# Moving two gate-decay tiles to a phase-local pool, deepening the FFN weight staging, and rescheduling the activation transposes between FFN blocks

A Trainium2 kernel in Tile, reviewed for correctness before it was run.

## The reference

~~~python
import jax, jax.numpy as jnp
from jax import lax
import numpy as np
D_MODEL = 2048
BATCH = 1
SEQ = 256
DEPTH = 1
GLA_HEADS = 4
GLA_DK = D_MODEL // 16
GLA_DV = D_MODEL // 8
GLA_GATE_RANK = 16
GLA_GATE_TAU = 16.0
GLA_CHUNK = 64
CONV_WIDTH = 4
NSA_HEADS = 8
NSA_KV_HEADS = 2
NSA_GROUP = NSA_HEADS // NSA_KV_HEADS
NSA_HEAD_DIM = 128
CMP_BLOCK = 32
CMP_STRIDE = 16
CMP_HIDDEN = 128
SEL_BLOCK = 64
SEL_TOPK = 16
WINDOW = 512
Q_BLOCK = 128
D_FF = -(-8 * D_MODEL // (3 * 256)) * 256
EPS = 1e-6
NEG = -1e30
GLA_QK = GLA_HEADS * GLA_DK
GLA_VW = GLA_HEADS * GLA_DV
GLA_QKV = 2 * GLA_QK + GLA_VW
NSA_QW = NSA_HEADS * NSA_HEAD_DIM
NSA_KVW = NSA_KV_HEADS * NSA_HEAD_DIM
MIX_WIDTH = GLA_VW + NSA_QW
PROJ_SIZES = (GLA_QKV, GLA_GATE_RANK, GLA_VW, NSA_QW, NSA_KVW, NSA_KVW, NSA_KVW, NSA_KVW, NSA_KVW, NSA_KVW, 3 * NSA_HEADS)
PROJ_WIDTH = sum(PROJ_SIZES)
kernel_name = 'hybrid_gla_nsa_block'
def rms_norm(u, g):
    uf = u.astype(jnp.float32)
    y = uf * lax.rsqrt(jnp.mean(uf * uf, axis=-1, keepdims=True) + EPS)
    return (y * g.astype(jnp.float32)).astype(u.dtype)
def causal_short_conv(u, w):
    s = u.shape[1]
    up = jnp.pad(u, ((0, 0), (CONV_WIDTH - 1, 0), (0, 0)))
    return sum(up[:, i:i + s] * w[i] for i in range(CONV_WIDTH))
def gla_mixer(q, k, v, gate_lr, out_gate, gate_w2, gate_b, norm_g):
    b_, s, _ = q.shape
    h, c = GLA_HEADS, GLA_CHUNK
    n_chunks = s // c
    log_a = jax.nn.log_sigmoid((gate_lr @ gate_w2 + gate_b).astype(jnp.float32)) / GLA_GATE_TAU
    def chunks(u, d):
        return u.reshape(b_, n_chunks, c, h, d).transpose(1, 0, 3, 2, 4)
    qc = chunks(q.astype(jnp.float32) * GLA_DK ** -0.5, GLA_DK)
    kc = chunks(k.astype(jnp.float32), GLA_DK)
    vc = chunks(v.astype(jnp.float32), GLA_DV)
    gc = chunks(log_a, GLA_DK)
    causal = jnp.tril(jnp.ones((c, c), dtype=bool))[:, :, None]
    def step(state, inp):
        qi, ki, vi, gi = inp
        b = jnp.cumsum(gi, axis=2)
        o_inter = jnp.einsum('bhtd,bhde->bhte', qi * jnp.exp(b), state)
        decay = jnp.exp(jnp.where(causal, b[:, :, :, None, :] - b[:, :, None, :, :], -jnp.inf))
        scores = jnp.einsum('bhtd,bhsd,bhtsd->bhts', qi, ki, decay)
        o_intra = jnp.einsum('bhts,bhse->bhte', scores, vi)
        b_last = b[:, :, -1:, :]
        state = (jnp.exp(b_last[:, :, 0, :])[..., None] * state
                 + jnp.einsum('bhsd,bhse->bhde', ki * jnp.exp(b_last - b), vi))
        return state, o_inter + o_intra
    state0 = jnp.zeros((b_, h, GLA_DK, GLA_DV), jnp.float32)
    _, o = lax.scan(step, state0, (qc, kc, vc, gc))
    o = o.transpose(1, 0, 3, 2, 4).reshape(b_, s, h, GLA_DV)
    o = rms_norm(o, norm_g) * jax.nn.silu(out_gate.astype(jnp.float32)).reshape(b_, s, h, GLA_DV)
    return o.reshape(b_, s, GLA_VW).astype(q.dtype)
def nsa_mixer(q, kc_raw, vc_raw, ks_raw, vs_raw, kw_raw, vw_raw, gate_logits,
              q_g, kc_g, ks_g, kw_g, k_pos, k_w1, k_w2, v_pos, v_w1, v_w2):
    b_, s, _ = q.shape
    hk, g, dh = NSA_KV_HEADS, NSA_GROUP, NSA_HEAD_DIM
    n_cmp = (s - CMP_BLOCK) // CMP_STRIDE + 1
    n_sel_blocks = s // SEL_BLOCK
    n_sel = min(SEL_TOPK, n_sel_blocks)
    scale = dh ** -0.5
    def heads(u, n):
        return u.reshape(b_, s, n, dh).transpose(0, 2, 1, 3)
    qh = rms_norm(heads(q, NSA_HEADS), q_g).reshape(b_, hk, g, s, dh)
    cmp_idx = jnp.arange(n_cmp)[:, None] * CMP_STRIDE + jnp.arange(CMP_BLOCK)[None, :]
    def compress(u, pos, w1, w2):
        blocks = u[:, :, cmp_idx] + pos
        flat = blocks.reshape(b_, hk, n_cmp, CMP_BLOCK * dh)
        return jax.nn.silu(flat @ w1) @ w2
    k_cmp = rms_norm(compress(heads(kc_raw, hk), k_pos, k_w1, k_w2), kc_g)
    v_cmp = compress(heads(vc_raw, hk), v_pos, v_w1, v_w2)
    cmp_end = jnp.arange(n_cmp) * CMP_STRIDE + CMP_BLOCK - 1
    c_start = jnp.arange(n_cmp)[:, None] * CMP_STRIDE
    s_start = jnp.arange(n_sel_blocks)[None, :] * SEL_BLOCK
    overlap = jnp.clip(jnp.minimum(c_start + CMP_BLOCK, s_start + SEL_BLOCK)
                       - jnp.maximum(c_start, s_start), 0, None).astype(jnp.float32) / CMP_STRIDE
    k_sel = rms_norm(heads(ks_raw, hk), ks_g).reshape(b_, hk, n_sel_blocks, SEL_BLOCK, dh)
    v_sel = heads(vs_raw, hk).reshape(b_, hk, n_sel_blocks, SEL_BLOCK, dh)
    win_pad = ((0, 0), (0, 0), (WINDOW, 0), (0, 0))
    k_win = jnp.pad(rms_norm(heads(kw_raw, hk), kw_g), win_pad)
    v_win = jnp.pad(heads(vw_raw, hk), win_pad)
    gates = jax.nn.sigmoid(gate_logits.astype(jnp.float32)).reshape(b_, s, hk, g, 3).transpose(0, 2, 3, 1, 4)
    gather_blocks = jax.vmap(jax.vmap(lambda blk, ix: blk[ix]))
    sel_offsets = jnp.arange(SEL_BLOCK)
    win_offsets = jnp.arange(WINDOW + Q_BLOCK)
    sel_ids = jnp.arange(n_sel_blocks)
    def query_block(s0):
        t = s0 + jnp.arange(Q_BLOCK)
        qb = lax.dynamic_slice_in_dim(qh, s0, Q_BLOCK, axis=3)
        sc = jnp.einsum('bhgqd,bhnd->bhgqn', qb, k_cmp).astype(jnp.float32) * scale
        mc = cmp_end[None, :] <= t[:, None]
        pc = jax.nn.softmax(jnp.where(mc, sc, NEG), axis=-1) * mc
        o_cmp = jnp.einsum('bhgqn,bhnd->bhgqd', pc.astype(v_cmp.dtype), v_cmp)
        imp = jnp.einsum('bhgqn,nj->bhqj', pc, overlap)
        jt = (t // SEL_BLOCK)[:, None]
        forced = (sel_ids == 0) | (sel_ids == jt) | (sel_ids == jt - 1)
        imp = jnp.where(sel_ids > jt, -jnp.inf, jnp.where(forced, jnp.inf, imp))
        _, idx = lax.top_k(imp, n_sel)
        ks = gather_blocks(k_sel, idx).reshape(b_, hk, Q_BLOCK, n_sel * SEL_BLOCK, dh)
        vs = gather_blocks(v_sel, idx).reshape(b_, hk, Q_BLOCK, n_sel * SEL_BLOCK, dh)
        kpos = (idx[..., None] * SEL_BLOCK + sel_offsets).reshape(b_, hk, Q_BLOCK, n_sel * SEL_BLOCK)
        ms = (kpos <= t[:, None])[:, :, None]
        ss = jnp.einsum('bhgqd,bhqkd->bhgqk', qb, ks).astype(jnp.float32) * scale
        ps = jax.nn.softmax(jnp.where(ms, ss, NEG), axis=-1)
        o_sel = jnp.einsum('bhgqk,bhqkd->bhgqd', ps.astype(vs.dtype), vs)
        kwb = lax.dynamic_slice_in_dim(k_win, s0, WINDOW + Q_BLOCK, axis=2)
        vwb = lax.dynamic_slice_in_dim(v_win, s0, WINDOW + Q_BLOCK, axis=2)
        wpos = s0 - WINDOW + win_offsets
        dist = t[:, None] - wpos[None, :]
        mw = (wpos[None, :] >= 0) & (dist >= 0) & (dist < WINDOW)
        sw = jnp.einsum('bhgqd,bhkd->bhgqk', qb, kwb).astype(jnp.float32) * scale
        pw = jax.nn.softmax(jnp.where(mw, sw, NEG), axis=-1)
        o_win = jnp.einsum('bhgqk,bhkd->bhgqd', pw.astype(vwb.dtype), vwb)
        gb = lax.dynamic_slice_in_dim(gates, s0, Q_BLOCK, axis=3)
        return gb[..., 0:1] * o_cmp + gb[..., 1:2] * o_sel + gb[..., 2:3] * o_win
    n_blocks = s // Q_BLOCK
    out = lax.map(query_block, jnp.arange(n_blocks) * Q_BLOCK)
    out = out.transpose(1, 0, 4, 2, 3, 5).reshape(b_, s, NSA_QW)
    return out.astype(q.dtype)
def hybrid_layer(x, attn_norm_g, w_in, gla_conv_w, gla_gate_w2, gla_gate_b, gla_norm_g,
                 nsa_q_norm_g, nsa_kc_norm_g, nsa_ks_norm_g, nsa_kw_norm_g,
                 cmp_k_pos, cmp_k_w1, cmp_k_w2, cmp_v_pos, cmp_v_w1, cmp_v_w2,
                 w_out, ffn_norm_g, w_gate, w_up, w_down):
    n = rms_norm(x, attn_norm_g)
    proj = n @ w_in
    offsets = np.cumsum(PROJ_SIZES)[:-1].tolist()
    (g_qkv, g_lr, g_out, nq, kc, vc, ks, vs, kw, vw, ng) = jnp.split(proj, offsets, axis=-1)
    g_qkv = jax.nn.silu(causal_short_conv(g_qkv, gla_conv_w))
    gq, gk, gv = jnp.split(g_qkv, [GLA_QK, 2 * GLA_QK], axis=-1)
    gla_out = gla_mixer(gq, gk, gv, g_lr, g_out, gla_gate_w2, gla_gate_b, gla_norm_g)
    nsa_out = nsa_mixer(nq, kc, vc, ks, vs, kw, vw, ng,
                        nsa_q_norm_g, nsa_kc_norm_g, nsa_ks_norm_g, nsa_kw_norm_g,
                        cmp_k_pos, cmp_k_w1, cmp_k_w2, cmp_v_pos, cmp_v_w1, cmp_v_w2)
    h = x + jnp.concatenate([gla_out, nsa_out], axis=-1) @ w_out
    m = rms_norm(h, ffn_norm_g)
    return h + (jax.nn.silu(m @ w_gate) * (m @ w_up)) @ w_down
def setup_inputs(seed: int = 0) -> dict:
    key = jax.random.key(seed)
    ks = jax.random.split(key, 22)
    def dense(k, shape, fan_in):
        return jax.random.normal(k, shape, jnp.float32) * fan_in ** -0.5
    def gain(k, d):
        return 1.0 + 0.02 * jax.random.normal(k, (DEPTH, d), jnp.float32)
    dh = NSA_HEAD_DIM
    return {
        'x': jax.random.normal(ks[0], (BATCH, SEQ, D_MODEL), jnp.float32),
        'attn_norm_g': gain(ks[1], D_MODEL),
        'w_in': dense(ks[2], (DEPTH, D_MODEL, PROJ_WIDTH), D_MODEL),
        'gla_conv_w': dense(ks[3], (DEPTH, CONV_WIDTH, GLA_QKV), CONV_WIDTH),
        'gla_gate_w2': dense(ks[4], (DEPTH, GLA_GATE_RANK, GLA_QK), GLA_GATE_RANK),
        'gla_gate_b': 0.02 * jax.random.normal(ks[5], (DEPTH, GLA_QK), jnp.float32),
        'gla_norm_g': gain(ks[6], GLA_DV),
        'nsa_q_norm_g': gain(ks[7], dh),
        'nsa_kc_norm_g': gain(ks[8], dh),
        'nsa_ks_norm_g': gain(ks[9], dh),
        'nsa_kw_norm_g': gain(ks[10], dh),
        'cmp_k_pos': 0.1 * jax.random.normal(ks[11], (DEPTH, CMP_BLOCK, dh), jnp.float32),
        'cmp_k_w1': dense(ks[12], (DEPTH, CMP_BLOCK * dh, CMP_HIDDEN), CMP_BLOCK * dh),
        'cmp_k_w2': dense(ks[13], (DEPTH, CMP_HIDDEN, dh), CMP_HIDDEN),
        'cmp_v_pos': 0.1 * jax.random.normal(ks[14], (DEPTH, CMP_BLOCK, dh), jnp.float32),
        'cmp_v_w1': dense(ks[15], (DEPTH, CMP_BLOCK * dh, CMP_HIDDEN), CMP_BLOCK * dh),
        'cmp_v_w2': dense(ks[16], (DEPTH, CMP_HIDDEN, dh), CMP_HIDDEN),
        'w_out': dense(ks[17], (DEPTH, MIX_WIDTH, D_MODEL), MIX_WIDTH),
        'ffn_norm_g': gain(ks[18], D_MODEL),
        'w_gate': dense(ks[19], (DEPTH, D_MODEL, D_FF), D_MODEL),
        'w_up': dense(ks[20], (DEPTH, D_MODEL, D_FF), D_MODEL),
        'w_down': dense(ks[21], (DEPTH, D_FF, D_MODEL), D_FF),
    }
def reference(x, attn_norm_g, w_in, gla_conv_w, gla_gate_w2, gla_gate_b, gla_norm_g,
              nsa_q_norm_g, nsa_kc_norm_g, nsa_ks_norm_g, nsa_kw_norm_g,
              cmp_k_pos, cmp_k_w1, cmp_k_w2, cmp_v_pos, cmp_v_w1, cmp_v_w2,
              w_out, ffn_norm_g, w_gate, w_up, w_down):
    for l in range(DEPTH):
        x = hybrid_layer(x, attn_norm_g[l], w_in[l], gla_conv_w[l], gla_gate_w2[l], gla_gate_b[l],
                         gla_norm_g[l], nsa_q_norm_g[l], nsa_kc_norm_g[l], nsa_ks_norm_g[l],
                         nsa_kw_norm_g[l], cmp_k_pos[l], cmp_k_w1[l], cmp_k_w2[l], cmp_v_pos[l],
                         cmp_v_w1[l], cmp_v_w2[l], w_out[l], ffn_norm_g[l], w_gate[l], w_up[l],
                         w_down[l])
    return x
_drawn_inputs = setup_inputs
def setup_inputs(seed=0):
    import zlib
    import numpy as np
    out = dict(_drawn_inputs(seed))
    spreads = {}
    factors = {'attn_norm_g': 4.508,
     'gla_gate_w2': 4.034,
     'gla_gate_b': 187.674,
     'gla_norm_g': 6.426,
     'nsa_q_norm_g': 8.0,
     'nsa_kc_norm_g': 200.0,
     'nsa_ks_norm_g': 8.0,
     'nsa_kw_norm_g': 8.0,
     'cmp_k_pos': 8.0,
     'ffn_norm_g': 13.061,
     'cmp_v_pos': 8.0}
    for name, (base, spread) in spreads.items():
        noise = np.random.default_rng([zlib.crc32(name.encode()), seed]).standard_normal(out[name].shape)
        drawn = base * np.exp(spread * noise) if base else spread * noise
        out[name] = __import__('jax').numpy.asarray(drawn.astype(out[name].dtype))
    for name, factor in factors.items():
        out[name] = (out[name] * factor).astype(out[name].dtype)
    return out
~~~

## The kernel before

This version deadlocked:

~~~text
DeadlockException: Deadlock detected!
Tile fadd_946_5524 (needed by I-5525, InstDMACopy from kernel.py::825) is waiting for a slot of tag 'fadd' of pool 'fs' (bufs=1); all of that tag's slots are held by fadd_924_5404.
Tile f2_899_5202 (needed by I-5206, InstTensorTensor from kernel.py::899) is waiting for a slot of tag 'f2' of pool 'fs' (bufs=4); all of that tag's slots are held by f2_820_4695, f2_821_4696, f2_897_5200, f2_898_5201.
Tile ftwo_923_5375 (needed by I-5376, InstActivation from kernel.py::482) is waiting for a slot of tag 'ftwo' of pool 'fp' (bufs=4); all of that tag's slots are held by ftwo_903_5214, ftwo_913_5274, ftwo_915_5305, ftwo_921_5344.
Tile fraw_941_5487 (needed by I-5488, InstDMACopy from kernel.py::817) is waiting for a slot of tag 'fraw' of pool 'fr' (bufs=3); all of that tag's slots are held by fraw_922_5373, fraw_925_5408, fraw_936_5450.
If the tiles on a line above must be live at the same time, raise bufs= for their tag or give some of them another tag.
  line 1000, in kernel: with _tile.TileContext(nc) as tc:
~~~

Parts that the change does not touch are left out, as marked.

~~~python
from contextlib import ExitStack, nullcontext
import concourse.bass as bass
import concourse.tile as tile
from concourse import mybir
from concourse._compat import with_exitstack
from concourse.masks import make_identity
F32 = mybir.dt.float32
F32R = mybir.dt.float32r
BF16 = mybir.dt.bfloat16
AF = mybir.ActivationFunctionType
ALU = mybir.AluOpType
AX = mybir.AxisListType
P = 128
S = 256
NT = S // P
D = 2048
KT = D // P
DFF = 5632
FB = 512
NFB = DFF // FB
EPS = 1e-6
NEG = -1e30
ISQ = 128.0 ** -0.5
NCMP = 15
TAU = 16.0
WARM = (3, 2, 1)
LINE = 256
LEVELS = (0, 1, 2, 4, 8, 16, 32, 64)
NLEV = len(LEVELS)
C_LR, C_GO, C_NQ, C_KC, C_KS, C_KW, C_NG = 2048, 2064, 3088, 4112, 4624, 5136, 5648
@with_exitstack
def kernel_body(
    ctx: ExitStack, tc: tile.TileContext, x, attn_norm_g, w_in, conv_w, gate_w2, gate_b, gla_norm_g,
    q_g, kc_g, ks_g, kw_g, k_pos, k_w1, k_w2, v_pos, v_w1, v_w2, w_out, ffn_norm_g, w_gate, w_up, w_down,
    out,
):
    nc = tc.nc
    act, mm = nc.scalar.activation, nc.tensor.matmul
    TT, TS, STT = nc.vector.tensor_tensor, nc.vector.tensor_scalar, nc.vector.scalar_tensor_tensor
    kp = ctx.enter_context(tc.tile_pool(name="kp", bufs=1))
    gp = ctx.enter_context(tc.tile_pool(name="gp", bufs=1))
    pp = ctx.enter_context(tc.tile_pool(name="pp", bufs=8, space=bass.MemoryType.PSUM))
    cp = tc.alloc_tile_pool(name="cp", bufs=1)
    s1p = tc.alloc_tile_pool(name="s1p", bufs=1)
    s2p = tc.alloc_tile_pool(name="s2p", bufs=1)
    wp = tc.alloc_tile_pool(name="wp", bufs=2)
    n_tiles = [0]
    def slot(pool, tag, bufs, align=None):
        def f(shape, dt=F32):
            n_tiles[0] += 1
            return pool.tile([P] + list(shape), dt, tag=tag, bufs=bufs, name=f"{tag}_{n_tiles[0]}", align_bytes=align)
        return f
    g4, g2, g1, small = slot(gp, "g4", 23, LINE), slot(s2p, "g2", 13), slot(s1p, "g1", 7), slot(s1p, "sm", 12)
    def bank():
        n_tiles[0] += 1
        return pp.tile([P, 512], F32, tag="bank", name=f"bank_{n_tiles[0]}")
    def behind(op):
        return tc.issue_after(op.ins) if op is not None else nullcontext()
    def f32(t):
        return t.bitcast(F32)
    urgent, later = [], []
    def side():
        for queue in (urgent, later):
            while queue:
                try:
                    next(queue[0])
                    return
                except StopIteration:
                    queue.pop(0)
    def drain(queue):
        while queue:
            for _ in queue.pop(0):
                pass
    def drive(mains, pace):
        credit = 0.0
        for m in mains:
            for units in m:
                credit += units
                while credit >= pace:
                    side()
                    credit -= pace
    last = {}
    def weight(tag, nk, w, bufs, dt=F32R):
        n_tiles[0] += 1
        if tag == "raw":
            t = wp.tile([P, 4 * 536], dt, tag=tag, bufs=bufs, name=f"{tag}_{n_tiles[0]}")
            return t[:, :nk * w].rearrange("p (k w) -> p k w", w=w)
        line = LINE // 4
        t = wp.tile([P, 2, 9 * line], dt, tag=tag, bufs=bufs, name=f"{tag}_{n_tiles[0]}", align_bytes=LINE)
        return t[:, :nk, :w]
    def load(src, nk, w):
        r = weight("raw", nk, w, 3, F32)
        last["dma"] = nc.sync.dma_start(r, src)
        return r
    def split(r, nk, w, k0=0, fine=False):
        res = []
        for k in range(k0, nk, 2):
            h, o = weight("hi", 2, w, 4), weight("lo", 2, w, 4)
            for i, n in ((0, 1), (1, 1)) if fine else ((0, 2),):
                act(h[:, i:i + n], r[:, k + i:k + i + n], AF.Copy)
                TT(o[:, i:i + n], r[:, k + i:k + i + n], f32(h[:, i:i + n]), ALU.subtract)
# ... lines 102 to 106 left out
    NQ = 4
    def load_x(q):
        xt = g4([NT, 512])
        nc.sync.dma_start(xt, xv[:, :, q * 512:(q + 1) * 512])
        return xt
# ... lines 112 to 124 left out
    W0 = 528
    rows0, rows, rows2 = g1([P]), g1([P]), g1([P])
    w2b = cp.tile([17, 512], F32, name="w2b")
    gng = cp.tile([P, 256], F32, name="gng")
    cw2 = cp.tile([P, 2, P], F32, name="cw2")
    nc.sync.dma_start(rows0[0:16, :], attn_norm_g.rearrange("o (c p) -> (o c) p", p=P))
    x_sb, first = [g4([NT, 512])], [weight("raw", 4, W0, 3, F32)]
    for c in range(2):
        k = slice(2 * c, 2 * c + 2)
        nc.sync.dma_start(x_sb[0][:, :, c * 256:(c + 1) * 256], xv[:, :, c * 256:(c + 1) * 256])
        nc.sync.dma_start(first[0][:, k], wi[2 * c * P:(2 * c + 2) * P, C_LR:C_LR + W0].rearrange("(k p) w -> p k w", p=P))
    x_sb.append(load_x(1))
    first.append(fetch(wi, 4, 4, C_LR, W0))
    x_sb += [load_x(2), load_x(3)]
    warm = g1([2, P])
    nc.vector.memset(warm, 0.0)
    act(g1([P]), warm[:, 0, :], AF.Silu)
    wb = bank()
    def warm_up(n):
# ... lines 144 to 146 left out
    ident = kp.tile([P, P], F32, name="ident")
    make_identity(nc, ident)
    mhalf = kp.tile([P, 16], F32, name="mhalf")
# ... lines 150 to 154 left out
    cols = kp.tile([P, 164], F32, name="cols")
# ... lines 156 to 161 left out
    kgain = cp.tile([P, 3], F32, name="kgain")
    def cols_rest():
# ... lines 164 to 173 left out
        nc.vector.tensor_copy(cols[:, 16:36], pc[:, P:P + 20])
        TS(kgain, gains[:, 1:4], gains[:, 0:1], None, ALU.mult)
        TS(gng, gng, ISQ, None, ALU.mult)
    def flip(src, q, gcol, hi, lo):
        for pair in range(2):
# ... lines 179 to 184 left out
            for part in range(2):
                for j in range(2):
                    k = 2 * pair + j
                    g, v = gcol[:, 4 * q + k:4 * q + k + 1], p[:, j * S:(j + 1) * S]
                    if part == 0:
                        last["a"] = act(hi[:, k, :], v, AF.Copy, scale=g)
                    else:
                        STT(lo[:, k, :], v, g, f32(hi[:, k, :]), ALU.mult, ALU.subtract)
    def squares(src, q, ss):
        for t in range(NT):
            junk = g2([512])
            act(junk, src[:, t, :], AF.Square, accum_out=ss[:, t, q:q + 1])
    def rms(out, ss):
        ms = small([NT])
        nc.vector.tensor_reduce(ms, ss, AX.X, ALU.add)
        TS(ms, ms, 1.0 / D, EPS, ALU.mult, ALU.add)
        rsqrt_(out, ms)
    def chunk(banks, xh, xl, ws, first_, end, parts=((0, 512),), t_first=False, onto=False):
# ... lines 203 to 205 left out
        for k, t in order:
            wh, wl = ws[k]
            for i, (a, m) in enumerate(((xh, wh), (xh, wl), (xl, wh))):
                for (off, w), bk in zip(parts, banks):
                    last["mm"] = mm(
                        bk[t], a[:, k, t * P:(t + 1) * P], m[:, off:off + w],
                        start=(first_ and k == 0 and i == 0), stop=(end and k == 3 and i == 2), skip_group_check=onto)
                yield 2
    n_h, n_l = [], []
    def proj(c0, evac, parts=((0, 512),), start=None):
        w = parts[-1][0] + parts[-1][1]
        banks = [[bank()[:, :pw] for _ in range(NT)] for _, pw in parts]
        ws = start(0) if start else None
        for q in range(NQ):
            if not start:
                ws = split(fetch(wi, 4 * q, 4, c0, w), 4, w)
            for i, u in enumerate(chunk(banks, n_h[q], n_l[q], ws, q == 0, q == 3, parts)):
                yield u
                if start and i == 6 and q < 3:
                    with behind(last["mm"] if q == 0 else None):
                        nxt = start(q + 1)
            if start and q < 3:
                ws = nxt
        evac(banks)
    ssx = cp.tile([P, NT, NQ], F32, name="ssx")
    rx = cp.tile([P, NT], F32, name="rx")
    rx2 = cp.tile([P, NT], F32, name="rx2")
    def first_chunk(q):
        hi, lo = g4([4, S], F32R), g4([4, S], F32R)
        n_h.append(hi)
        n_l.append(lo)
        r = first[q] if q < 2 else fetch(wi, 4 * q, 4, C_LR, W0)
        turn = flip(x_sb[q], q, ag, hi, lo)
        next(turn)
# ... lines 240 to 243 left out
        next(turn)
        with behind(have_cols if q == 0 else None), behind(last["a"]):
            res = split(r, 2, W0, fine=q == 0)
        for _ in turn:
# ... lines 248 to 254 left out
        if q == 3:
            rms(rx, ssx)
            TT(rx2, rx, rx, ALU.mult)
            urgent.append(cols_rest())
        return res
    lrT = cp.tile([17, S], F32, name="lrT")
    nc.gpsimd.memset(lrT, 1.0)
    gout = [g4([NT, 512]) for _ in range(2)]
    def ev_go(b):
        def f(banks):
            if b == 0:
                lr = small([NT, 16])
                for t in range(NT):
                    TS(lr[:, t, :], banks[0][t][:, 0:16], rx[:, t:t + 1], None, ALU.mult)
            for t in range(NT):
                at = 0
                for bk in banks:
                    src = bk[t][:, 16:] if b == 0 and at == 0 else bk[t]
                    n = src.shape[1]
                    act(gout[b][:, t, at:at + n], src, AF.Silu, scale=rx[:, t:t + 1])
                    at += n
            if b == 0:
                later.append(gla_gate(lr))
        return f
    lmask = cp.tile([P, NLEV, P], F32, name="lmask")
    cneg = cp.tile([P, 2, P], BF16, name="cneg")
    identb = cp.tile([P, P], BF16, name="identb")
    mneg = cp.tile([P, NT, NCMP], F32, name="mneg")
    mone = cp.tile([P, NT, NCMP], F32, name="mone")
    def affine(ap, pattern, base, cm, fill=0.0):
        nc.gpsimd.affine_select(
            out=ap, in_=ap, pattern=pattern, compare_op=ALU.is_ge, fill=fill, base=base, channel_multiplier=cm)
    def constants():
        nc.gpsimd.memset(lmask, 1.0)
        for li, l in enumerate(LEVELS):
            if l == 0:
                affine(lmask[:, li, :], [[-1, P]], 0, 1)
                affine(lmask[:, li, :], [[1, P]], 0, -1)
                continue
            nb = P // (2 * l)
            v = lmask[:, li, :].rearrange("p (b h i) -> p b h i", h=2, i=l)
            nc.gpsimd.memset(v[:, :, 0, :], 0.0)
            affine(v[:, :, 1, :], [[-2 * l, nb], [0, l]], 0, 1)
            affine(v[:, :, 1, :], [[2 * l, nb], [0, l]], l - 1, -1)
        cnegf = g1([2, P])
        nc.gpsimd.memset(cnegf, 0.0)
        affine(cnegf, [[0, 2], [-1, P]], 0, 1, NEG)
        nc.vector.tensor_copy(cneg, cnegf)
        nc.vector.tensor_copy(identb, ident)
        nc.gpsimd.memset(mneg, 0.0)
        affine(mneg, [[P, NT], [-16, NCMP]], -31, 1, NEG)
        nc.gpsimd.memset(mone, 1.0)
        affine(mone, [[P, NT], [-16, NCMP]], -31, 1, 0.0)
    dec = {}
    def gla_gate(lr):
        dec["f"], dec["r"] = g4([4, S]), g4([4, S])
        nc.gpsimd.memset(dec["r"], 0.0)
        for _ in range(20):
            yield
        p = bank()
        for t in range(NT):
            transpose(p[:16, t * P:(t + 1) * P], lr[:, t, :])
        nc.vector.tensor_copy(lrT[:16, :], p[:16, :S])
        for _ in range(24):
            yield
        z, pz = dec["f"], []
        for i in range(2):
            pz.append(bank())
            for h in range(2):
                c = (2 * i + h) * P
                mm(pz[i][:, h * S:(h + 1) * S], w2b[:, c:c + P], lrT, start=True, stop=True)
                yield
        for i in range(2):
            act(z[:, 2 * i:2 * i + 2, :], pz[i], AF.Abs)
        yield
        act(z, z, AF.Exp, scale=-1.0)
        for _ in range(4):
            yield
        act(z, z, AF.Ln, bias=1.0)
        for i in range(2):
            zi = z[:, 2 * i:2 * i + 2, :]
            STT(zi, pz[i].rearrange("p (h s) -> p h s", h=2), 0.0, zi, ALU.min, ALU.subtract)
        yield
    qT, kT = g4([4, S]), g4([4, S])
    v_sb = [g4([1024]) for _ in range(NT)]
    def turn_pair(src, pair):
        p = bank()
        for j in range(2):
            for t in range(NT):
                c = (2 * pair + j) * P
                transpose(p[:, j * S + t * P:j * S + (t + 1) * P], src[:, t, c:c + P])
            yield
        return p.rearrange("p (j s) -> p j s", j=2)
    def scaled(banks):
        u = g4([NT, 512])
        for t in range(NT):
            act(u[:, t, :], banks[0][t], AF.Copy, scale=rx[:, t:t + 1])
        return u
    def conv(u, ct, dst):
        for _ in range(8):
            yield
        for pair in range(2):
            ps = yield from turn_pair(u, pair)
            y = g2([2, S])
            for c in range(2):
                ch = ct + 2 * pair + c
                TS(y[:, c, :], ps[:, c, :], cw[:, 3, ch:ch + 1], None, ALU.mult)
                for i in range(1, 4):
                    STT(y[:, c, i:], ps[:, c, :S - i], cw[:, 3 - i, ch:ch + 1], y[:, c, i:], ALU.mult, ALU.add)
            yield from dst(pair, y)
    def ev_conv(ct, dst):
        def f(banks):
            urgent.append(conv(scaled(banks), ct, dst))
        return f
    def to_qk(dst):
# ... lines 370 to 388 left out
    def gla_decay(hp):
        e = dec[hp] = {}
        hs = slice(2 * hp, 2 * hp + 2)
        def cut(a, l):
            return a.rearrange("p h (n r i) -> p (h n) r i", r=2, i=l)
        f_, r_, q_, k_ = (a[:, hs, :] for a in (dec["f"], dec["r"], qT, kT))
        for l in LEVELS[1:]:
            e[l] = g2([2, S])
            f, r, q, k, ev = (cut(a, l) for a in (f_, r_, q_, k_, e[l]))
            n = f.shape[1]
# ... lines 399 to 405 left out
            if l > 1:
                TT(ev[:, :, 0, :], ev[:, :, 0, :], k[:, :, 0, :], ALU.mult)
            else:
                nc.vector.tensor_copy(ev[:, :, 0, :], k[:, :, 0, :])
            TT(ev[:, :, 1, :], ev[:, :, 1, :], q[:, :, 1, :], ALU.mult)
            yield
            yield
        off = e["off"] = g2([2, S])
        for b, (a, m) in enumerate(((r_, k_), (f_, q_))):
            tb = slice(b * P, (b + 1) * P)
# ... lines 416 to 418 left out
    def gla_scores(h, b, res):
        tb = slice(b * P, (b + 1) * P)
        e, sc = dec[h // 2], g1([P])
        nc.gpsimd.memset(sc, 0.0)
        for part in (LEVELS[4:], LEVELS[:4]):
            p, at = bank(), 0
            todo = []
            for l in part:
                if l == 0:
                    u, w, o, n = kT[:, h, tb], qT[:, h, tb], p[:, at:at + P], P
                    todo.append((sc, lmask[:, 0, :], o))
                else:
                    u = e[l][:, h % 2, tb]
                    w, so, mk = (a.rearrange("p (n r i) -> p n r i", r=2, i=l)[:, :, 1, :]
                                 for a in (u, sc, lmask[:, LEVELS.index(l), :]))
                    o, n = p[:, at:at + P // 2].rearrange("p (n i) -> p n i", i=l), P // 2
                    todo.append((so, mk, o))
                mm(o, u, w, start=True, stop=True)
                at += n
                yield
            for t in todo:
                nc.vector.copy_predicated(t[0], t[1].bitcast(mybir.dt.uint32), t[2])
        res["s"] = sc
    def gla_out(h, r0, r1):
        pof = bank()
        off = dec[h // 2]["off"][:, h % 2, :]
        mm(pof[:, 0:P], off[:, 0:P], off[:, P:], start=True, stop=True)
        yield
        sof = g1([P])
        act(sof, pof[:, 0:P], AF.Copy)
        ve = slice(h * 256, (h + 1) * 256)
# ... lines 450 to 455 left out
        yield
        ss = small([NT])
        for t in range(NT):
            junk = g1([256])
            act(junk, po[:, t * 256:(t + 1) * 256], AF.Square, accum_out=ss[:, t:t + 1])
        ro = small([NT])
        TS(ro, ss, ISQ * ISQ / 256, EPS, ALU.mult, ALU.add)
        rsqrt_(ro, ro)
        y = g2([NT, 256])
        gv = slice((h % 2) * 256, (h % 2 + 1) * 256)
        for t in range(NT):
            STT(y[:, t, :], po[:, t * 256:(t + 1) * 256], ro[:, t:t + 1], gng, ALU.mult, ALU.mult)
            TT(y[:, t, :], y[:, t, :], gout[h // 2][:, t, gv], ALU.mult)
        urgent.append(gla_turn(h, y))
    def gla_turn(h, y):
        for _ in range(20):
            yield
        if h % 2 == 0:
            m_h[h // 2], m_l[h // 2] = g4([4, S], F32R), g4([4, S], F32R)
        p = bank()
        for j in range(2):
# ... lines 477 to 514 left out
    def ev_kv(br):
        def f(banks):
# ... lines 517 to 519 left out
            if br == 1:
                gate = st["gate"] = cp.tile([P, NT, 24], F32, name="gate")
# ... lines 522 to 560 left out
    kcm = cp.tile([P, 2 * NCMP], F32, name="kcm")
    vcm = [cp.tile([P, 2, P], F32R, name=f"vcm{i}") for i in range(2)]
# ... lines 563 to 618 left out
    def ev_nq(kv):
        def f(banks):
# ... lines 621 to 627 left out
            s_ = sc[kv] = cp.tile([P, NT, 4], F32, name=f"sc{kv}")
            for t in range(NT):
                TS(s_[:, t, :], ss[:, t, :], rx2[:, t:t + 1], 1.0 / 128, ALU.mult, ALU.mult)
            TS(s_, s_, EPS, None, ALU.add)
            rsqrt_(s_.rearrange("p t h -> p (t h)"), s_.rearrange("p t h -> p (t h)"))
            for t in range(NT):
                TS(s_[:, t, :], s_[:, t, :], rx[:, t:t + 1], ISQ, ALU.mult, ALU.mult)
            urgent.append(turn_q(kv, q))
        return f
    def turn_q(kv, q):
        for _ in range(11):
            yield
        qf, qh, ql = g4([4, S]), g4([4, S], F32R), g4([4, S], F32R)
        for pair in range(2):
            js = slice(2 * pair, 2 * pair + 2)
# ... lines 643 to 646 left out
    def nsa_scores(kv, t, res):
# ... lines 648 to 651 left out
        gv = st["gate"][:, t, 12 * kv:12 * kv + 12].rearrange("p (h b) -> p b h", b=3)
        pr = [g4([2, 2, ns]) for _ in range(2)] if t else [g4([4, 2, ns])]
        pr = [pr[j // 2][:, j % 2] if t else pr[0][:, j] for j in range(4)]
        mxs, nb, sums = small([4, 2]), small([4, 2]), small([4, 2])
        pc_ = bank()
        for j in range(4):
# ... lines 658 to 668 left out
            for b in range(2):
                act(pr[j][:, b, :], sv[:, b, :], AF.Exp, bias=nb[:, j, b:b + 1], scale=scv[:, j:j + 1],
                    accum_out=sums[:, j, b:b + 1])
        cpad = g2([4, P])
        nc.gpsimd.memset(cpad, 0.0)
        c = cpad[:, :, :NCMP]
        TT(c, pc_[:, :4 * NCMP].rearrange("p (h n) -> p h n", h=4), scv.unsqueeze(2).to_broadcast([P, 4, NCMP]), ALU.mult)
        TT(c, c, mneg[:, t, :].unsqueeze(1).to_broadcast([P, 4, NCMP]), ALU.add)
        mx = small([4])
        nc.vector.tensor_reduce(mx, c, AX.X, ALU.max)
        TT(c, c, mx.unsqueeze(2).to_broadcast([P, 4, NCMP]), ALU.subtract)
        act(c, c, AF.Exp)
        sm = small([4])
        nc.vector.tensor_reduce(sm, c, AX.X, ALU.add)
        nc.vector.reciprocal(sm, sm)
        TT(sm, sm, gv[:, 0, :], ALU.mult)
        TT(c, c, mone[:, t, :].unsqueeze(1).to_broadcast([P, 4, NCMP]), ALU.mult)
        TT(c, c, sm.unsqueeze(2).to_broadcast([P, 4, NCMP]), ALU.mult)
        rs = small([4, 2])
        nc.vector.reciprocal(rs, sums)
        TT(rs, rs, gv[:, 1:3, :].rearrange("p b h -> p h b"), ALU.mult)
        for j in range(4):
            for b in range(2):
                TS(pr[j][:, b, :], pr[j][:, b, :], rs[:, j, b:b + 1], None, ALU.mult)
        res.update(pr=pr, c=cpad)
    def nsa_out(kv, t, res):
        pr, c, tb = res["pr"], res["c"], slice(t * P, (t + 1) * P)
        if t == 0:
            m_h[2 + kv], m_l[2 + kv] = g4([4, S], F32R), g4([4, S], F32R)
        todo = [None] + [(b, s_) for b in range(2) for s_ in range(t + 1)]
        pts = []
        def turn(i):
            pt = bank()
            for j in range(4):
                src = pr[j][:, todo[i][0], todo[i][1] * P:(todo[i][1] + 1) * P] if i else c[:, j, :]
                transpose(pt[:, j * P:(j + 1) * P], src)
                if j % 2:
                    yield
            pts.append((g2([512], F32R), g2([512], F32R)))
            in_parts(*pts[i], pt)
        po = bank()
        yield from turn(0)
        for i, at in enumerate(todo):
            if i + 1 < len(todo):
                yield from turn(i + 1)
            vh, vl = (st[v][:, at[0], at[1], kv * P:(kv + 1) * P] for v in ("vh", "vl")) if i else (v[:, kv, :] for v in vcm)
            for j, (v, p) in enumerate(((vh, pts[i][0]), (vh, pts[i][1]), (vl, pts[i][0]))):
                mm(po, v, p, start=(i == 0 and j == 0), stop=(i == len(todo) - 1 and j == 2))
                yield
        put_mix(2 + kv, slice(0, 4), tb, po.rearrange("p (j s) -> p j s", j=4))
    def nsa_mix():
        tiles = [(kv, t) for kv in range(2) for t in range(NT)]
        res = {u: {} for u in tiles}
        def ready(u):
            while u[0] not in nq:
                yield
        for i, u in enumerate(tiles):
# ... lines 726 to 734 left out
    ssh = kp.tile([P, NT, NQ], F32, name="ssh")
    hscale, hback = kp.tile([P, NT], F32, name="hscale"), kp.tile([P, NT], F32, name="hback")
    def w_out_half(half):
        for n in range(4):
# ... lines 739 to 745 left out
            if half:
                hi, lo = g4([4, S], F32R), g4([4, S], F32R)
                hT_h.append(hi)
                hT_l.append(lo)
                urgent.append(turn_h(n, hi, lo))
    SEVENS = [(0, 2, 4), (0, 2, 4, 5)] + [(0, 1, 2, 3, 4, 5, 6)] * 9
    ADDED = [(), ()] + [(0, 3, 6)] * 9
    EARLY = (0, 2, 4, 5)
    LATE = {0: (1, 3, 6)}
    OLD = (1, 3)
    ORDERS = [OLD + (0, 5, 2, 4, 6, 7), (0, 1, 2, 3, 4, 6, 5, 7)] + [(0, 1, 2, 3, 4, 5, 6, 7)] * 9
    forms = {}
    turned = set()
    def pair_forms(pair, v):
        f = g2([4, P])
        forms[pair] = None
        a0, a1, b0, b1 = v[:, 0, :P], v[:, 0, P:], v[:, 1, :P], v[:, 1, P:]
        TT(f[:, 0], b1, a1, ALU.subtract)
        TT(f[:, 1], f[:, 0], b0, ALU.subtract)
        TT(f[:, 2], b0, b1, ALU.subtract)
        TT(f[:, 3], a0, f[:, 1], ALU.add)
        r = forms[pair] = g4([2, 4, P], F32R)
        in_parts(r[:, 0], r[:, 1], f)
    def turn_h(n, hi, lo):
        for _ in range(4 if n < 3 else 0):
            yield
        squares(h_sb[n], n, ssh)
        if n == 0:
            TS(hback, ssh[:, :, 0], 1.0 / 512, EPS, ALU.mult, ALU.add)
            rsqrt_(hscale, hback)
            TT(hback, hback, hscale, ALU.mult)
        hs = g4([NT, 512])
        for t in range(NT):
            act(hs[:, t, :], h_sb[n][:, t, :], AF.Copy, scale=hscale[:, t:t + 1])
        for pair in range(2):
            p = bank()
            for j in range(2):
                k = 2 * pair + j
                for t in range(NT):
                    transpose(p[:, j * S + t * P:j * S + (t + 1) * P], hs[:, t, k * P:(k + 1) * P])
                yield
            v = g2([2, S])
            for j in range(2):
                k = 2 * pair + j
                g = fg[:, 4 * n + k:4 * n + k + 1]
                act(v[:, j, :], p[:, j * S:(j + 1) * S], AF.Copy, scale=g)
            ks = slice(2 * pair, 2 * pair + 2)
            in_parts(hi[:, ks, :], lo[:, ks, :], v)
            turned.update((4 * n + 2 * pair, 4 * n + 2 * pair + 1))
            if 2 * n + pair in EARLY:
                pair_forms(2 * n + pair, v)
    def late_forms(pair):
        k = 2 * pair % 4
        v = g2([2, S])
        TT(v, *(f32(x[pair // 2][:, k:k + 2, :]) for x in (hT_h, hT_l)), ALU.add)
        pair_forms(pair, v)
    rf = kp.tile([P, NT], F32, name="rf")
    fw = {}
    def ffn_pools():
        nonlocal g2, small
        for pool in (wp, s2p, s1p, cp):
            pool.release()
        fr = ctx.enter_context(tc.tile_pool(name="fr", bufs=1, reuse_waits="tile"))
        fs = ctx.enter_context(tc.tile_pool(name="fs", bufs=1, reuse_waits="tile"))
        fp = ctx.enter_context(tc.tile_pool(name="fp", bufs=1, reuse_waits="tile"))
        fw["raw"], fw["two"] = slot(fr, "fraw", 3, LINE), slot(fp, "ftwo", 4, LINE)
        g2, small = slot(fs, "f2", 4), slot(fs, "fm", 4)
        fw["sum"], fw["added"] = slot(fs, "fsum", 3, LINE), slot(fs, "fadd", 1, LINE)
    def load4(parts):
        r, at = fw["raw"]([4, 512]) if fw else weight("raw", 4, 512, 3, F32), 0
        for mat, k0, nk, c0 in parts:
            nc.sync.dma_start(r[:, at:at + nk], rows_of(mat, k0, nk, c0))
            at += nk
        return r
    def rows_of(mat, k0, nk, c0):
        return mat[k0 * P:(k0 + nk) * P, c0:c0 + 512].rearrange("(k p) w -> p k w", p=P)
    def added_sums(a, c0):
        s = fw["added"]([2, 512])
        gb, ua, ub = (rows_of(m[0], k, 1, c0) for m, k in ((w_gate, a + 1), (w_up, a), (w_up, a + 1)))
        nc.gpsimd.dma_start(s[:, 0:1], gb)
        nc.gpsimd.dma_start(s[:, 1:2], ua)
        nc.gpsimd.dma_start(s, ub.to_broadcast([P, 2, 512]), accum_op=ALU.add)
        return s
    def two_parts():
        w = fw["two"]([2, 4, 512], F32R)
        return w[:, 0], w[:, 1]
    def parts_of(src):
        if not fw:
            return split(src, 4, 512)
        n = src.shape[1]
        hi, lo = two_parts()
        in_parts(hi[:, :n], lo[:, :n], src)
        return [(hi[:, k], lo[:, k]) for k in range(n)]
    def gate_up(fb, aTs, before):
        banks = {}
        def product(q, a, w, k):
            if q not in banks:
                banks[q] = bank()
                new = True
            else:
                new = False
            for i, (x, m) in enumerate(((a[0], w[k][0]), (a[0], w[k][1]), (a[1], w[k][0]))):
                todo[q] -= 1
                mm(banks[q], x, m, start=new and i == 0, stop=todo[q] == 0, skip_group_check=q == 8 and seeded)
        def tokens(k, t):
            assert k in turned
            return tuple(x[k // 4][:, k % 4, t * P:(t + 1) * P] for x in (hT_h, hT_l))
        order, sevens = ORDERS[fb], SEVENS[fb]
        last7 = max(sevens, key=order.index)
        seeded = all(pair in sevens for pair in order[:order.index(last7)])
        todo = dict.fromkeys((1, 5, 6, 7), 3 * len(sevens))
        todo.update(dict.fromkeys((2, 3, 4), 3 * len(sevens) + 6 * (8 - len(sevens))))
        todo[8] = 6 * (8 - len(sevens))
        for at, pair in enumerate(order):
            if fb == 0 and at == len(OLD):
                ffn_pools()
            a, b = 2 * pair, 2 * pair + 1
            if pair in sevens:
                added = pair in ADDED[fb]
                if added:
                    s1 = added_sums(a, fb * FB)
                r = load4([(w_gate[0], a, 2, fb * FB), (w_up[0], a, 1 if added else 2, fb * FB)])
                w = parts_of(r[:, 0:3])
                if not added:
                    s1 = fw["sum"]([2, 512])
                    TT(s1, r[:, 1:3], r[:, 3:4].to_broadcast([P, 2, 512]), ALU.add)
                s2 = fw["sum"]([2, 512])
                TT(s2[:, 0], s1[:, 1], r[:, 1], ALU.add)
                TT(s2[:, 1], s2[:, 0], r[:, 0], ALU.add)
                f = [tuple(forms[pair][:, i, j] for i in range(2)) for j in range(4)]
                product(1, tokens(b, 0), w, 1)
                yield 2
                product(2, tokens(a, 0), w, 0)
                yield 2
                product(3, f[3], w, 2)
                yield 2
                hi_, lo_ = two_parts()
                in_parts(hi_[:, 0:2], lo_[:, 0:2], s1)
                in_parts(hi_[:, 2:4], lo_[:, 2:4], s2)
                w = [(hi_[:, k], lo_[:, k]) for k in range(4)]
                for q, x, k in ((5, f[0], 0), (7, f[2], 1), (6, f[1], 2), (4, tokens(a, 1), 3)):
                    product(q, x, w, k)
                    yield 2
            else:
                w = parts_of(load4([(w_gate[0], a, 2, fb * FB), (w_up[0], a, 2, fb * FB)]))
                for q, t, m in ((2, 0, 0), (3, 0, 1), (4, 1, 0), (8, 1, 1)):
                    for j in range(2):
                        product(q, tokens(a + j, t), w, 2 * m + j)
                        yield 2
            if pair == last7:
                q1, q7u, q5u, q57u = (g2([512]) for _ in range(4))
                act(q1, banks[1], AF.Copy)
                TT(q7u, banks[6], q1, ALU.add)
                TT(q5u, banks[5], q7u, ALU.subtract)
                TT(q7u, banks[7], q7u, ALU.add)
                TT(q57u, banks[5], q7u, ALU.subtract)
                if seeded:
                    banks[8] = bank()
                    nc.scalar.copy(banks[8], q57u)
                if before is not None:
                    urgent.append(before)
        if fb == 0:
            drain(urgent)
            rms(rf, ssh)
            TT(rf, rf, hback, ALU.mult)
        gs = []
        for t, (g, gq, u_, uq) in enumerate(((q1, 2, q5u, 3), (q7u, 4, q57u, 8))):
            TT(g, banks[gq], g, ALU.add)
            act(g, g, AF.Silu, scale=rf[:, t:t + 1])
            if uq == 8 and seeded:
                u_ = banks[8]
            else:
                TT(u_, banks[uq], u_, ALU.add)
            STT(g, u_, rf[:, t:t + 1], g, ALU.mult, ALU.mult)
            gs.append(g)
        turns[fb] = turn_act(gs, aTs)
    turns = {}
    def turn_act(gs, aTs):
        hi, lo = g4([4, S], F32R), g4([4, S], F32R)
        aTs.append((hi, lo))
        for t in range(NT):
            ts = slice(t * P, (t + 1) * P)
            p = bank()
            for j in range(4):
                mm(p[:, j * P:(j + 1) * P], gs[t][:, j * P:(j + 1) * P], ident, is_transpose=True,
                   start=(j == 0), stop=(j == 3), skip_group_check=True)
                if j % 2:
                    yield
            pv = p.rearrange("p (j s) -> p j s", j=4)
            in_parts(hi[:, :, ts], lo[:, :, ts], pv)
    def down(f0, aTs, last):
        todo = list(LATE.get(f0, ()))
        for m in range(2):
            banks = [[bank() for _ in range(NT)] for _ in range(2)]
            for i in range(2):
                for t in range(NT):
                    nc.scalar.copy(banks[i][t], h_sb[2 * m + i][:, t, :])
            for f, (ah, al) in enumerate(aTs):
                end = f == len(aTs) - 1
                for i, n in enumerate((2 * m, 2 * m + 1)):
                    ws = parts_of(load4([(w_down[0], 4 * (f0 + f), 4, n * 512)]))
                    yield from chunk([banks[i]], ah, al, ws, False, end, t_first=last and end, onto=True)
                    if todo:
                        late_forms(todo.pop(0))
                    if not end:
                        continue
                    for t in range(NT):
                        if not last:
                            nc.scalar.copy(h_sb[n][:, t, :], banks[i][t])
                            continue
                        for c in range(0, 512, 256):
                            cs = slice(c, c + 256)
                            (nc.vector.tensor_copy if c else nc.scalar.copy)(h_sb[n][:, t, cs], banks[i][t][:, cs])
                            nc.sync.dma_start(out[t * P:(t + 1) * P, n * 512 + c:n * 512 + c + 256], h_sb[n][:, t, cs])
    drive([proj(C_LR, ev_go(0), ((0, 256), (256, 272)), first_chunk)], 2)
    constants()
    drive([proj(C_GO + 512, ev_go(1)), proj(0, ev_conv(0, to_qk(qT))), proj(512, ev_conv(4, to_qk(kT))),
           proj(1024, ev_conv(8, to_v(0))), proj(1536, ev_conv(12, to_v(1)))], 1.5)
    later.append(gla_mix())
    drive([proj(C_KC, ev_kc), proj(C_KS, ev_kv(0)),
           proj(C_KW, ev_kv(1), ((0, 256), (256, 280))), proj(C_NQ, ev_nq(0))], 2.5)
    later.append(nsa_mix())
    drive([proj(C_NQ + 512, ev_nq(1))], 2.5)
    h_sb += [load_x(q) for q in range(NQ)]
    drive([w_out_half(0)], 2)
    drain(urgent)
    drain(later)
    drive([w_out_half(1)], 6)
    acts = []
    for f in range(NFB):
        drive([gate_up(f, acts, turns.get(f - 1))], 2 if f == 0 else 3)
        if f == NFB - 1:
            urgent.append(turns[f])
        if f:
            drive([down(f - 1, acts[f - 1:f], False)], 3)
    drive([down(NFB - 1, acts[NFB - 1:], True)], 3)
_INS = ['x', 'attn_norm_g', 'w_in', 'gla_conv_w', 'gla_gate_w2', 'gla_gate_b', 'gla_norm_g', 'nsa_q_norm_g',
        'nsa_kc_norm_g', 'nsa_ks_norm_g', 'nsa_kw_norm_g', 'cmp_k_pos', 'cmp_k_w1', 'cmp_k_w2', 'cmp_v_pos',
        'cmp_v_w1', 'cmp_v_w2', 'w_out', 'ffn_norm_g', 'w_gate', 'w_up', 'w_down']
def kernel(**inputs):
# ... lines 986 to 992 left out
    for name in _INS:
# ... lines 994 to 997 left out
        args.append(nc.dram_tensor(f"in_{name}_dram", a.shape, _mybir.dt.from_np(a.dtype), kind="ExternalInput").ap())
    args.append(nc.dram_tensor("out_0_dram", (S, D), _mybir.dt.float32, kind="ExternalOutput").ap())
# ... lines 1000 to 1004 left out
~~~

## The change

The change removes the slot deadlock in the FFN phase. In blocks whose bank 8 is seeded, the previous block's transposes are now queued after the first pair, so the gated tiles leave tag `f2` before the next four are taken. A pause of six steps between the two token halves lets the single spare PSUM bank be evacuated before it is reused. The GLA decay tiles move from `g4` to a tag in `s2p`, which is released before the FFN pools are opened, and the 8 KiB saved per partition pays for a fourth `fraw` slot.

~~~diff
--- before.py
+++ after.py
@@ -49,9 +49,10 @@
         def f(shape, dt=F32):
             n_tiles[0] += 1
             return pool.tile([P] + list(shape), dt, tag=tag, bufs=bufs, name=f"{tag}_{n_tiles[0]}", align_bytes=align)
         return f
-    g4, g2, g1, small = slot(gp, "g4", 23, LINE), slot(s2p, "g2", 13), slot(s1p, "g1", 7), slot(s1p, "sm", 12)
+    g4, g2, g1, small = slot(gp, "g4", 21, LINE), slot(s2p, "g2", 13), slot(s1p, "g1", 7), slot(s1p, "sm", 12)
+    g4m = slot(s2p, "g4m", 2, LINE)
     def bank():
         n_tiles[0] += 1
         return pp.tile([P, 512], F32, tag="bank", name=f"bank_{n_tiles[0]}")
     def behind(op):
@@ -306,9 +307,9 @@
         nc.gpsimd.memset(mone, 1.0)
         affine(mone, [[P, NT], [-16, NCMP]], -31, 1, 0.0)
     dec = {}
     def gla_gate(lr):
-        dec["f"], dec["r"] = g4([4, S]), g4([4, S])
+        dec["f"], dec["r"] = g4m([4, S]), g4m([4, S])
         nc.gpsimd.memset(dec["r"], 0.0)
         for _ in range(20):
             yield
         p = bank()
@@ -807,9 +808,9 @@
             pool.release()
         fr = ctx.enter_context(tc.tile_pool(name="fr", bufs=1, reuse_waits="tile"))
         fs = ctx.enter_context(tc.tile_pool(name="fs", bufs=1, reuse_waits="tile"))
         fp = ctx.enter_context(tc.tile_pool(name="fp", bufs=1, reuse_waits="tile"))
-        fw["raw"], fw["two"] = slot(fr, "fraw", 3, LINE), slot(fp, "ftwo", 4, LINE)
+        fw["raw"], fw["two"] = slot(fr, "fraw", 4, LINE), slot(fp, "ftwo", 4, LINE)
         g2, small = slot(fs, "f2", 4), slot(fs, "fm", 4)
         fw["sum"], fw["added"] = slot(fs, "fsum", 3, LINE), slot(fs, "fadd", 1, LINE)
     def load4(parts):
         r, at = fw["raw"]([4, 512]) if fw else weight("raw", 4, 512, 3, F32), 0
@@ -891,8 +892,10 @@
                 for q, t, m in ((2, 0, 0), (3, 0, 1), (4, 1, 0), (8, 1, 1)):
                     for j in range(2):
                         product(q, tokens(a + j, t), w, 2 * m + j)
                         yield 2
+            if before is not None and (at == 0 if seeded else pair == last7):
+                urgent.append(before)
             if pair == last7:
                 q1, q7u, q5u, q57u = (g2([512]) for _ in range(4))
                 act(q1, banks[1], AF.Copy)
                 TT(q7u, banks[6], q1, ALU.add)
@@ -901,10 +904,8 @@
                 TT(q57u, banks[5], q7u, ALU.subtract)
                 if seeded:
                     banks[8] = bank()
                     nc.scalar.copy(banks[8], q57u)
-                if before is not None:
-                    urgent.append(before)
         if fb == 0:
             drain(urgent)
             rms(rf, ssh)
             TT(rf, rf, hback, ALU.mult)
@@ -932,8 +933,10 @@
                 if j % 2:
                     yield
             pv = p.rearrange("p (j s) -> p j s", j=4)
             in_parts(hi[:, :, ts], lo[:, :, ts], pv)
+            for _ in range(6 if t == 0 else 0):
+                yield
     def down(f0, aTs, last):
         todo = list(LATE.get(f0, ()))
         for m in range(2):
             banks = [[bank() for _ in range(NT)] for _ in range(2)]
~~~

## The check

The check is the build for the chip, then a run in the instruction-level simulator with its race detector on. The run must end, and the outputs must be finite and agree with the reference within bounds. The ways it can end:

A. it passes
B. a data race: two accesses to the same memory (SBUF, PSUM or DRAM) that nothing orders, a PSUM bank conflict among them
C. a semaphore race: a wait that different increments can meet, or an increment or clear that is not ordered with a wait and can change what the wait sees
D. deadlock or hang: instructions wait on each other for ever, whether the build finds the cycle, the simulator stops, or the run times out
E. NaN or inf turns up in an output or on the way
F. wrong values: finite, but they differ from the reference by more than the check allows
G. a read of memory that was never written or still holds another tile's data, or an access out of bounds
H. the build refuses the kernel: no space, an operand or instruction that the hardware rules do not allow, or a check of the builder such as low-precision accumulation
I. the chip stops the program with an error

## The review, before the run

**Old deadlock, blocks 2 to 10.** `seeded` is true there: `order` is 0..7 and the sevens are 0..6. Pair 0 opens banks 1, 2, 3, 5, 7, 6 and 4, which is seven. The turn's `p` is the eighth and precedes `banks[8] = bank()`. About 50 yields at 2 units and pace 3 give some 33 side steps, and the turn needs 11. Both gated tiles therefore leave `f2` before `q1, q7u, q5u, q57u` are needed. The old cycle is closed.

**Space.** A `g4` slot is 1024 floats, 4 KiB. Two move to `s2p`, and one 8 KiB `fraw` slot is added after `s2p` is released. The sum balances apart from alignment.

**`g4` at 21.** The FFN steady state is 8 (`hT_h`, `hT_l`) + 4 (`h_sb`) + 7 (`forms`) + 2 (`acts`) = 21, an exact fit. A turn's `hi`/`lo` wait only for a `down` traced earlier. The last turn overlaps `down(9)`, but `forms` and `hT` have had their last reader by then. The NSA phase also loses two slots that the decay tiles used to give back. Parts of it are not shown, so some deadlock risk remains.

**Block 1, the least trusted place.** `ORDERS[1]` is (0,1,2,3,4,6,5,7) and `SEVENS[1]` is (0,2,4,5). `last7` is 5, at index 6, and pair 1 comes before it outside the sevens. `seeded` is therefore false, and `before` is still appended only at `pair == last7`.

- Yields up to that point: 7+8+7+8+7+8+7 = 52, or 104 units. That is 34 side steps with 2 units of credit left.
- Pair 7 adds 8 yields. The total of 120 units is 40 side steps, so the turn gets 6 steps inside `gate_up(1)`.
- The old turn needed 5: two yields per half, then the end. It finished in time.
- The new turn needs 11 because of `for _ in range(6 if t == 0 else 0): yield`. Steps 1 and 2 transpose token half 0. Step 3 runs its `in_parts` and enters the pause. Step 6 is the fourth pause yield.

The main loop then runs `down(0, acts[0:1], False)` with no `drain(urgent)` between. `acts[0]` exists, because `aTs.append((hi, lo))` ran at step 1, but columns 128:256 of both tiles have not been written.

In `down(0)` credit restarts at 0, so side steps fall after yields 2, 3, 5, 6 and 8. Those are steps 7 to 11, and the `in_parts` for `t == 1` is traced at step 11, after yield 8.

`chunk` yields once per matmul group. Its order lines are not shown, but `t_first=False` implies k outermost. Yields 1 to 3 are (k 0, t 0) and yields 4 to 6 are (k 0, t 1), which read `a[:, 0, 128:256]` of `ah` and `al`. These matmuls are traced before their producer. Even an order by pairs of k reaches t 1 at group 7, still too early.

Tile derives dependencies from trace order, so it records a write-after-read and makes `in_parts` wait for the matmul. The matmul reads bytes of a reused `g4` slot that still belong to an earlier tile, and the simulator refuses that read.

**Does block 1 deadlock first?** `q57u` waits for the second gated tile of block 0, hence for the second `p`, which now comes after `down(0)`'s four banks. Banks 4, 5 and 8 stay held and five slots can be freed. Four go to `down` and one to `p`, so this should schedule.

**Other points.**
- Seeding bank 8 by `nc.scalar.copy` and accumulating with `start=False` is unchanged, as is the seeding in `down`.
- `dec["f"]` and `dec["r"]` take exactly the two `g4m` slots, once.
- The last block's turn gets about 64 side steps in `down(9)`, against 11 needed.
- Numerics are untouched.

Chances: A 3%, B 1%, C 1%, D 10%, E 3%, F 3%, G 76%, H 3%, I 0%.

Forecast: G.

## The result

The version read memory that it had not written, or went out of bounds.

~~~text
RuntimeError: Attempt to read data for sbuf tensor g4_826_4713 (id: 680) accessed memory that's potentially conflicting with
  - g4_544_3184 (line 51, id: 464)
~~~

## The repair

A later version passed the same check. Against the failing version:

~~~diff
--- before.py
+++ after.py
@@ -971,18 +971,19 @@
     drive([proj(C_NQ + 512, ev_nq(1))], 2.5)
     h_sb += [load_x(q) for q in range(NQ)]
     drive([w_out_half(0)], 2)
     drain(urgent)
     drain(later)
     drive([w_out_half(1)], 6)
     acts = []
     for f in range(NFB):
         drive([gate_up(f, acts, turns.get(f - 1))], 2 if f == 0 else 3)
+        drain(urgent)
         if f == NFB - 1:
             urgent.append(turns[f])
         if f:
             drive([down(f - 1, acts[f - 1:f], False)], 3)
     drive([down(NFB - 1, acts[NFB - 1:], True)], 3)
 _INS = ['x', 'attn_norm_g', 'w_in', 'gla_conv_w', 'gla_gate_w2', 'gla_gate_b', 'gla_norm_g', 'nsa_q_norm_g',
         'nsa_kc_norm_g', 'nsa_ks_norm_g', 'nsa_kw_norm_g', 'cmp_k_pos', 'cmp_k_w1', 'cmp_k_w2', 'cmp_v_pos',
         'cmp_v_w1', 'cmp_v_w2', 'w_out', 'ffn_norm_g', 'w_gate', 'w_up', 'w_down']
 def kernel(**inputs):
~~~

## Why

**The fault.** Three places combine.

- `turn_act` gained `for _ in range(6 if t == 0 else 0): yield`, so it needs 11 side steps where it needed 5.
- In a block that is not `seeded`, `urgent.append(before)` still waits for `pair == last7`.
- The main loop calls `down(f - 1, acts[f - 1:f], False)` without checking that the turn has ended.

**The arithmetic in block 1.** `ORDERS[1]` is (0,1,2,3,4,6,5,7) and `SEVENS[1]` is (0,2,4,5). Pair 1 precedes `last7` = 5, so `seeded` is false. The turn is queued after 7+8+7+8+7+8+7 = 52 yields. That is 104 units and 34 side steps at pace 3. Pair 7 adds 8 yields, for 120 units and 40 side steps. The turn gets 6 of its 11 steps.

Step 3 has traced `in_parts` for `t == 0`, and step 6 is the fourth pause yield. `aTs.append((hi, lo))` ran in step 1, so `acts[0]` looks complete although columns 128:256 are unwritten.

In `down(0)` the remaining steps fall after yields 2, 3, 5, 6 and 8. The second `in_parts` is traced after yield 8. With k outermost, yields 4 to 6 are (k 0, t 1), which read `a[:, k, t * P:(t + 1) * P]`. Nothing traced earlier writes those bytes of this tile, so they still belong to the slot's previous tenant.

**The tile in the message.** Names share one counter, and the change leaves the number of calls before this point the same. In the old message `f2_820` and `f2_821` are block 1's `q1` and `q7u`. This count supports it:

- `q5u`, `q57u`: 822, 823
- pair 7's `fraw`, `ftwo`: 824, 825
- the old turn's two `g4` tiles and two banks: 826 to 829
- `down(0)`: 8 banks, 4 loads of two tiles and 3 `late_forms` of three tiles, 25 in all, to 854
- block 2: seven pairs of five tiles and seven banks, 42 in all, to 896

Its `q1` is then 897, as printed. So `g4_826` is `hi` of block 0's turn, traced in block 1. `down(0)` reads it as `ah`, which is also the operand of the first matmul at t 1.

**The repair.** `drain(urgent)` after `drive([gate_up(...)])` runs steps 7 to 11 before `down(0)` is traced. Both writes then precede every read, so Tile records a read after a write. This is a cure, and it is the only line in the repair. It does no work in the other trips. At f = 0 the queue is already empty. From block 2 on the turn is queued after pair 0, and 34 steps cover its 11. At f = 10 the drain stands before `urgent.append(turns[f])`, and `down(9)` offers 64 steps.

The `g4m` tag, the fourth `fraw` slot and the earlier append in seeded blocks did not cause the fault, and the repair leaves them alone.

**Not settled.** The message names no instruction, and the order lines of `chunk` are left out. Whether shortening the pause in block 1 would also do is not run.

## On a chip

Probably yes: the matmul has no wait on its producer, so it would take whatever the slot held before, with no error. If k is outermost, the (k 0, t 1) products of the first chunk go wrong, in output rows 128 to 255 and columns 0 to 511. This rests on the code and on the Trainium skill's page "Trainium Architecture — The Big Picture", where engines are ordered only by semaphores; no chip run is shown.

## The review in hindsight

The review was right in both the letter and the place. What decided it was counting block 1 separately instead of trusting the seeded blocks, where 34 steps cover 11. It found 6 steps offered against 11 needed. It then noted that `aTs.append((hi, lo))` had already made `acts[0]` look ready, and placed the late `in_parts` after yield 8 against a read at yields 4 to 6.

It handled the left-out order lines of `chunk` well by testing a second possible order. It also asked whether a slot deadlock in block 1 would come first, and expected the block to schedule. The result, which is not a deadlock message, agrees. No real flaw is found.

The code offered one more hint. `tokens` guards its operands with `assert k in turned`, while `down` has no such guard on `acts`.

## What to carry to other kernels

When work is traced by a side queue that advances by credit, adding yields to a producer moves its writes later in trace order. Recount the steps needed against the steps offered in every trip, above all in trips that take a different branch. A handle published before its tile is fully written proves nothing, so drain the queue or assert completion before tracing the consumer. Tile orders accesses as they are traced, and a read traced before its write gets no wait for it.
